# A change to a kernel

A Trainium2 kernel in Tile for eight cores. Each change is traced through the code before it is run; then its result is given, and at the end why.

## The inputs

From the reference program:

~~~python
D_MODEL = 1024
BATCH = 1
SEQ = 128
DEPTH = 2
DEC_BATCH = 1
DEC_SEQ = 256
PAST_LEN = 128
GRID_W = 64
HEAD_DIM = 64
D_ATT = D_MODEL // 2
D_CMLP = D_MODEL // 4
D_CONV = D_MODEL - D_ATT - D_CMLP
D_MIX = D_ATT + D_CMLP + D_CONV
H_ATT = D_ATT // HEAD_DIM
H_CMLP = D_CMLP // HEAD_DIM
CHUNK = 128
CONV_W = 3
NA_KH = 8
NA_KW = 16
NA_QB = 16
NA_KB = 32
D_IN = 3 * D_ATT + 2 * D_CMLP + 3 * D_CONV
D_FF = 2816
N_EXPERTS = 8
TOP_K = 2
N_MOD = 6
EPS = 1e-6
NEG_INF = -1e30
N_DENSE = (DEPTH + 1) // 2
N_MOE = DEPTH // 2
kernel_name = "hybrid_natten_gmlp_shortconv_dit_step"
_drawn_inputs = setup_float32
def setup_float32(seed: int = 0) -> dict:
    key = jax.random.key(0)
    ks = jax.random.split(key, 24)
    nrm = lambda k, shape, s: jax.random.normal(k, shape, jnp.float32) * s
    cache_shape = (DEC_BATCH, DEPTH, PAST_LEN, H_ATT, HEAD_DIM)
    return {
        'x_prompt': nrm(ks[0], (BATCH, SEQ, D_MODEL), 1.0),
        'x_sample': nrm(ks[1], (DEC_BATCH, DEC_SEQ, D_MODEL), 1.0),
        'cache_k': nrm(ks[2], cache_shape, 1.0),
        'cache_v': nrm(ks[3], cache_shape, 1.0),
        'c': nrm(ks[4], (DEC_BATCH, D_MODEL), 1.0),
        'c_ctx': nrm(ks[5], (D_MODEL,), 1.0),
        'w_ada': nrm(ks[6], (DEPTH, D_MODEL, N_MOD * D_MODEL), 0.5 * D_MODEL ** -0.5),
        'b_ada': nrm(ks[7], (DEPTH, N_MOD * D_MODEL), 0.01),
        'norm_g': 1.0 + nrm(ks[8], (DEPTH, 4, D_MODEL), 0.01),
        'w_in': nrm(ks[9], (DEPTH, D_MODEL, D_IN), D_MODEL ** -0.5),
        'w_out': nrm(ks[10], (DEPTH, D_MIX, D_MODEL), D_MIX ** -0.5),
        'rpb': nrm(ks[11], (DEPTH, H_ATT, 2 * NA_KH - 1, 2 * NA_KW - 1), 0.1),
        'g_v': 1.0 + nrm(ks[12], (DEPTH, D_CMLP), 0.01),
        'w_s': nrm(ks[13], (DEPTH, H_CMLP, CHUNK, CHUNK), CHUNK ** -0.5),
        'b_s': 1.0 + nrm(ks[14], (DEPTH, H_CMLP, CHUNK), 0.01),
        'w_conv': nrm(ks[15], (DEPTH, D_CONV, CONV_W), CONV_W ** -0.5),
        'w_ffn_gu': nrm(ks[16], (N_DENSE, D_MODEL, 2 * D_FF), D_MODEL ** -0.5),
        'w_ffn_d': nrm(ks[17], (N_DENSE, D_FF, D_MODEL), D_FF ** -0.5),
        'w_router': nrm(ks[18], (N_MOE, D_MODEL, N_EXPERTS), D_MODEL ** -0.5),
        'w_moe_gu': nrm(ks[19], (N_MOE, N_EXPERTS, D_MODEL, 2 * D_FF), D_MODEL ** -0.5),
        'w_moe_d': nrm(ks[20], (N_MOE, N_EXPERTS, D_FF, D_MODEL), D_FF ** -0.5),
    }
def setup_float32(seed=0):
    import zlib
    import numpy as np
    out = dict(_drawn_inputs(seed))
    spreads = {}
    factors = {'rpb': 200.0,
     'g_v': 141.561,
     'b_s': 200.0,
     'cache_k': 8.0,
     'cache_v': 5.527,
     'norm_g': 2.875}
    for name, (base, spread) in spreads.items():
        noise = np.random.default_rng([zlib.crc32(name.encode()), seed]).standard_normal(out[name].shape)
        drawn = base * np.exp(spread * noise) if base else spread * noise
        out[name] = __import__('jax').numpy.asarray(drawn.astype(out[name].dtype))
    for name, factor in factors.items():
        out[name] = (out[name] * factor).astype(out[name].dtype)
    return out
def setup_inputs():
    return {k: jnp.asarray(v).astype(jnp.bfloat16) for k, v in setup_float32(0).items()}
~~~

## The kernel

This version passes the check below. Parts that the changes do not touch are left out, as marked.

~~~python
import numpy as np
import ml_dtypes
import concourse.bass as bass
from concourse import mybir
BF = mybir.dt.bfloat16
F32 = mybir.dt.float32
I32 = mybir.dt.int32
ALU = mybir.AluOpType
AF = mybir.ActivationFunctionType
AX = mybir.AxisListType
GROUPS = [list(range(8))]
ALL = ("core_a", "core_b", "hbm")
PAIR = ("core_a", "core_b")
EPS = 1e-6
def input_shard_spec():
    return {
        "cache_k": (None, None, None, ALL, None),
        "cache_v": (None, None, None, ALL, None),
        "c": (None, ALL),
        "c_ctx": (ALL,),
        "w_ada": (None, ALL, None),
        "rpb": (None, ALL, None, None),
# ... lines 23 to 28 left out
def _window_mask():
    c = np.arange(64)
    start = np.clip(c - 8, 0, 48)
    valid = (c[None, :] >= start[:, None]) & (c[None, :] < start[:, None] + 16)
    m = np.where(valid, 0.0, -1e30).astype(np.float32)
    return np.tile(m, (2, 4)).astype(ml_dtypes.bfloat16)
def kernel(tc, ins, outs):
    nc = tc.nc
    V, S, G, T, SP = nc.vector, nc.scalar, nc.gpsimd, nc.tensor, nc.sync
    W = 384
    SYNC = mybir.DependencyInfo(mybir.DependencyClass.Sync, mybir.DependencyReason.DATA)
# ... lines 40 to 42 left out
    iota_d = nc.inline_tensor(np.tile(np.arange(1, W + 1), (128, 1)).astype(np.float16))
    tab_d = nc.inline_tensor(np.concatenate([np.eye(8), np.tile(7 - np.arange(8), (8, 1)), np.tile(np.arange(8), (8, 1))], 1).astype(np.float32))
    scr = [nc.dram_tensor(f"toep{l}", [64, 7, 128], BF) for l in range(2)]
# ... lines 46 to 52 left out
    ):
        psp = [psum_main]
        def ps(shape, dt=F32):
            n = int(np.prod(shape[1:]))
            full = psp[0].tile([128, 512 if dt == F32 else 1024], dt, name="ps", tag="ps")
            v = full[: shape[0], :n]
            if len(shape) == 3:
                v = v.rearrange("p (a b) -> p a b", a=shape[1])
            elif len(shape) == 4:
                v = v.rearrange("p (a b c) -> p a b c", a=shape[1], b=shape[2])
            return v
        def kt(shape, dt, name, tag=None):
            return keep.tile(shape, dt, name=name, tag=tag or name)
# ... lines 66 to 88 left out
        V.memset(mhalf[:], -0.5)
        pad = kt([64, 2, 7, 128], BF, "pad", tag="fs")
        G.memset(pad[:], 0.0)
        zp = [kt([32, 388], BF, f"zp{l}", tag="zp") for l in range(1)][0]
        V.memset(zp[:], 0.0)
        def table(func):
            S.activation(dmy[:, 1:2], dmy[:, 0:1], func)
        craw = kt([128, 2], BF, "craw")
        S.dma_start(out=craw[:, 0:1], in_=ins["c_ctx"][:].rearrange("(p o) -> p o", o=1))
        table(AF.Silu)
        wada = {}
        def load_ada(l, j):
            t = ring.tile([128, 2048], BF, name="w", tag="w")
            d = SP.dma_start(out=t[:], in_=ins["w_ada"][l, :, j * 2048:(j + 1) * 2048])
            wada[l, j] = t
            return d
# ... lines 105 to 117 left out
        SP.dma_start(out=stg1[:], in_=ins["b_ada"][:, :].rearrange("l (n p) -> (l n) p", p=128))
        SP.dma_start(out=stg2[:], in_=ins["norm_g"][:, :, :].rearrange("l f (n p) -> (l f n) p", p=128))
        for l in range(2):
            SP.dma_start(out=pad[:, l, :, 48:79],
                         in_=ins["rpb"][l, 0:1, 4:11, :].broadcast_to([64, 7, 31]))
        def after(dma, send):
            tc.add_manual_dep(dma.ins, send, SYNC, reason="keep the DMA engines free for the exchange")
        def load_win(l, dep, mid=lambda: None):
            t = tmp.tile([128, 8, 352], BF, name="win", tag="win", bufs=1)
            w = ins["w_in"]
            offs = [(1024, 64, 224), (1792, 32, 288), (1536, 32, 320), (0, 64, 0), (512, 64, 64), (2048, 32, 128),
                    (2304, 32, 160), (2560, 32, 192)]
            for i, (src, n, dst) in enumerate(offs):
                d = SP.dma_start(out=t[:, :, dst:dst + n],
                                 in_=w[l, :, bass.ds(pid * n + src, n)].rearrange("(k p) c -> p k c", p=128))
                if i == 0 and dep:
                    after(d, dep)
                if i == 4:
                    mid()
            return t
        def load_wout(l, dep=None, js=(0, 1, 2, 3)):
            ts = []
            w = ins["w_out"]
            for j in js:
                t = ring.tile([128, 2, 1024], BF, name="w", tag="w")
                d = SP.dma_start(out=t[0:64], in_=w[l, 128 * j:128 * j + 128, :].rearrange("(r p) n -> p r n", p=64))
                if j == js[0] and dep:
                    after(d, dep)
                SP.dma_start(out=t[64:96], in_=w[l, 512 + 64 * j:512 + 64 * j + 64, :].rearrange("(r p) n -> p r n", p=32))
                SP.dma_start(out=t[96:128], in_=w[l, 768 + 64 * j:768 + 64 * j + 64, :].rearrange("(r p) n -> p r n", p=32))
                ts.append(t)
            return ts
        moe_w = []
        am1w = kt([128, 2, 8, 256], BF, "am1w", tag="am1")
        ex_id = [pid]
        NF = (12, 10)
        def moe_tile(j):
            if j < 2:
                return am1w[:, j]
            if j == 12:
                return kt([128, 2, 1024], BF, "wx", tag="fs")
            if j == 13:
                return hall[:].rearrange("p a b c -> p (a b c)")[:, 0:2048].rearrange("p (k c) -> p k c", k=2)
            if j == 14:
                ahead.append(ring.tile([128, 8, 256], BF, name="w", tag="w"))
            if j == 18:
                return ahead[0]
            return ring.tile([128, 8, 256] if is_up(j) else [128, 2, 1024], BF, name="w", tag="w")
        def is_up(j):
            return j < 12 or 18 <= j < 28
        ahead = []
        moe_h = [0]
        def load_moe(n, dep=None):
            gu, wd = ins["w_moe_gu"], ins["w_moe_d"]
            for i in range(n):
                j, h = moe_h[0] // 2, moe_h[0] % 2
                moe_h[0] += 1
                if h == 0:
                    moe_w.append(moe_tile(j))
                t = moe_w[j]
                e, i2 = j // 18, j % 18
                if is_up(j):
                    c = e * 1536 + (i2 // 2) * 256 + (i2 % 2) * 2816
                    d = SP.dma_start(out=t[:, 4 * h:4 * h + 4, :],
                                     in_=gu[0, bass.ds(ex_id[e], 1), 512 * h:512 * h + 512, c:c + 256].rearrange("e (k p) c -> p (e k) c", p=128))
                else:
                    r = e * 1536 + (i2 - NF[e]) * 256 + 128 * h
                    d = SP.dma_start(out=t[:, h, :], in_=wd[0, bass.ds(ex_id[e], 1), r:r + 128, :].rearrange("e p n -> p (e n)"))
                if i == 0 and dep:
                    after(d, dep)
        def w_up(e, f):
            b, h = e * 18 + f // 2 * 2, (f % 2) * 128
            return moe_w[b][:, :, h:h + 128], moe_w[b + 1][:, :, h:h + 128]
        def w_down(e, f):
            return moe_w[e * 18 + NF[e] + f // 2][:, f % 2, :]
        wsr = kt([128, 2, 128], BF, "wsr")
        ckr = kt([128, 2, 64], BF, "ckr")
        cv2 = kt([128, 2, 64], BF, "cv2")
        cv = [cv2[:, l, :] for l in range(2)]
        gvb2 = kt([128, 2, 32], BF, "gvb2")
        gvb = [gvb2[:, l, :] for l in range(2)]
        bsr2 = kt([1, 2, 384], BF, "bsr2")
        bsr = [bsr2[:, l, :] for l in range(2)]
        wcv = kt([32, 2, 3], BF, "wcv")
        mask = kt([128, 256], BF, "mask")
# ... lines 203 to 209 left out
        def load_toep(l, eng=SP):
            for h in range(2):
                for t in range(2):
                    src = bass.AP(scr[l], (3 - 2 * t - h) * 128 + 63, [[7 * 128 - 1, 64], [128, 4], [1, 64]])
                    eng.dma_start(out=toep2[h * 64:h * 64 + 64, l, t, :].rearrange("p (a b) -> p a b", a=4), in_=src)
        def mask_toep(l):
            G.tensor_tensor(toep2[:, l], toep2[:, l], mask[:].unsqueeze(1).broadcast_to([128, 2, 256]), ALU.add)
        def load_params_a():
            for l in range(2):
                SP.dma_start(out=scr[l][:, :, :], in_=pad[:, l])
            SP.dma_start(out=ckr[:], in_=ins["cache_k"][0, :, :, 0, :].rearrange("l t d -> t l d"))
            SP.dma_start(out=mask[:], in_=mask_d[:, :])
        def load_params_b():
            load_toep(0)
            load_ada(0, 1)
            SP.dma_start(out=wcv[:], in_=ins["w_conv"][:, :, :].rearrange("l c j -> c l j"))
            SP.dma_start(out=wsr[:], in_=ins["w_s"][:, 0].rearrange("l p q -> p l q"))
            SP.dma_start(out=gvb2[:], in_=ins["g_v"][:, :].unsqueeze(0).broadcast_to([128, 2, 32]))
            load_ada(0, 2)
            SP.dma_start(out=cv2[:], in_=ins["cache_v"][0, :, :, 0, :].rearrange("l t d -> t l d"))
            for l in range(2):
                SP.dma_start(out=bsr2[:, l, :].rearrange("p (c q) -> p c q", c=3), in_=ins["b_s"][l, 0:1, :].unsqueeze(1).broadcast_to([1, 3, 128]))
            SP.dma_start(out=xo[0:16, :], in_=ins["x_prompt"][0, bass.ds(pid * 16, 16), :])
            SP.dma_start(out=xo[16:48, :], in_=ins["x_sample"][0, bass.ds(pid * 32, 32), :])
        def load_moe_params():
            SP.dma_start(out=tri[:], in_=tri_d[:, :])
            SP.dma_start(out=iot[:], in_=iota_d[:, :])
            SP.dma_start(out=own[:], in_=tab_d[bass.ds(pid, 1), :].broadcast_to([128, 24]))
            SP.dma_start(out=wrr[:], in_=ins["w_router"][0].rearrange("(k p) e -> p k e", p=128))
        def warm(n):
            p = ps([128, 512])
            for _ in range(n):
                T.matmul(p, lhsT=ones, rhs=wide[:], start=True, stop=True)
        with tc.collective(replica_groups=GROUPS, shared_outs=[b[:] for b in shared], sems=28) as cc:
            semi = iter(range(28))
            def send(dst, src, pat, kind="repeat"):
                sem = cc.sems[next(semi)]
                inc = cc.remote_dma_broadcast_einops(dst, src, remote_sem=sem, **{kind: pat})
                cc.wait_inc(sem, inc, acquire=[dst])
                return cc.last_trigger.ins.name
            warm(8)
            chl = kt([128, 4], BF, "chl")
            V.tensor_copy(chl[:, 0:2], csil[:])
            ec = V.tensor_tensor(chl[:, 2:4], csil[:], chl[:, 0:2], ALU.subtract).ins.name
            mod = [kt([128, 6, 8, 2], F32, f"mod{l}") for l in range(2)]
            def ada_part(l, j, msend, off):
                p = ps([128, 16, 4])
                w = wada[l, j]
                for n in range(16):
                    T.matmul(p[:, n, :], lhsT=w[:, n * 128:(n + 1) * 128], rhs=chl[:], start=True, stop=True)
                return V.tensor_reduce(msend[:, off:off + 32].rearrange("p (n s) -> p n s", s=2),
                                p.rearrange("p n (h s) -> p n s h", h=2), AX.X, ALU.add)
            def ada_sum(l, i0, i1, recv):
                n = (i1 - i0) * 16
                mv = mod[l][:, i0:i1].rearrange("p i d s -> p (i d s)")
                V.tensor_reduce(mv, recv[:].rearrange("p r f -> p f r"), AX.X, ALU.add)
                bv = bT[:, l * 48 + i0 * 8:l * 48 + i1 * 8]
                V.tensor_tensor(mod[l][:, i0:i1].rearrange("p i d s -> p (i d) s"),
                                mod[l][:, i0:i1].rearrange("p i d s -> p (i d) s"),
                                bv.unsqueeze(2).broadcast_to([128, n // 2, 2]), ALU.add)
            m0s = kt([128, 32], F32, "m0s")
            e0 = ada_part(0, 0, m0s, 0).ins.name
# ... lines 272 to 279 left out
            rx = kt([128, 3], F32, "rx")
            warm(7)
            bT = kt([128, 96], F32, "bT")
            p = ps([128, 96], BF)
# ... lines 284 to 291 left out
            def root_recip(out, mean, scale=1.0):
                S.activation(out, mean, AF.Abs_reciprocal_sqrt, bias=epst[:mean.shape[0]], scale=scale)
            def rsqrt_mean(out, in_, scale, n):
                t = tmp.tile([128, 3], F32, name="rsm", tag="rsm")
                V.tensor_scalar(t[:in_.shape[0], :n], in_, scale, EPS, ALU.mult, ALU.add)
                G.tensor_tensor(out, t[:in_.shape[0], :n], mhalf[:in_.shape[0], :n], ALU.pow)
            ada_sum(0, 0, 2, m0r)
# ... lines 299 to 302 left out
            def gb(l, f):
                return gT[:, l, f, :].unsqueeze(2).broadcast_to([128, 8, 2])
            V.scalar_tensor_tensor(Am[0][:], mod[0][:, 1], 1.0, gb(0, 0), ALU.add, ALU.mult)
            root_recip(rx[:], ss[:], 1.0 / 1024)
            dx = kt([128, 3, 2, 128], BF, "dx")
            for t in range(3):
                S.activation(dx[:, t, 0, :], ident[:], AF.Copy, scale=rx[:, t:t + 1])
                V.scalar_tensor_tensor(dx[:, t, 1, :], ident[:], rx[:, t:t + 1], dx[:, t, 0, :], ALU.mult, ALU.subtract)
            warm(6)
            pxn = [ps([128, 384]) for _ in range(8)]
            for k in range(8):
# ... lines 314 to 317 left out
            for k in range(8):
                p = pxn[k]
                for s_, a, b in ((0, 0, 128), (1, 128, 384)):
                    if k % 2:
                        S.activation(hT0[:, k, a:b], p[:, a:b], AF.Identity, scale=Am[0][:, k, s_:s_ + 1], bias=mod[0][:, 0, k, s_:s_ + 1])
                    else:
                        V.tensor_scalar(hT0[:, k, a:b], p[:, a:b], Am[0][:, k, s_:s_ + 1], mod[0][:, 0, k, s_:s_ + 1], ALU.mult, ALU.add)
            table(AF.Gelu_apprx_tanh)
            mask_toep(0)
# ... lines 327 to 332 left out
            def trans_k(l):
                p = ps([64, 128], BF)
                T.transpose(p, ckr[:, l, :], ident[:])
                V.tensor_copy(kcT[l][:], p)
            def trans_w(l):
                p = ps([128, 128], BF)
                T.transpose(p, wsr[:, l, :], ident[:])
                V.tensor_copy(wsT[l][:], p)
            def conv_diag(l):
                for j in range(3):
                    V.tensor_scalar(dw[l][:, j, :], ident[0:32, 0:32], wcf[:, l, j:j + 1], None, ALU.mult)
            def mix_params(l):
                V.scalar_tensor_tensor(Af[l][:], mod[l][:, 4], 1.0, gb(l, 2), ALU.add, ALU.mult)
                V.tensor_tensor(Gm[l][:], mod[l][:, 2], gb(l, 1), ALU.mult)
                V.tensor_tensor(Gf[l][:], mod[l][:, 5], gb(l, 3), ALU.mult)
            def split(fn):
                for s, a, b in ((0, 0, 16), (1, 16, 48)):
                    last = fn(s, slice(a, b))
                return last
            def mulvec(out, in_, vec):
                split(lambda s, c: V.tensor_tensor(out[:, :, c], in_[:, :, c], vec[:, :, s:s + 1].broadcast_to([128, 8, c.stop - c.start]), ALU.mult))
            def sum_sq(src):
                sq = tmp.tile([128, 8, 48], BF, name="sq", tag="sq", bufs=1)
                S.activation(sq[:], src, AF.Square)
                return sq
            def rms_col(sq):
                pc = ps([48, 1])
                for k in range(8):
                    T.matmul(pc, lhsT=sq[:, k, :], rhs=onem[:, 0:1], start=k == 0, stop=k == 7)
                r = tmp.tile([48, 1], F32, name="rr", tag="rr")
                root_recip(r[:], pc)
                return r
            def rms_wide(sq):
                pr = ps([128, 48])
                for k in range(8):
                    T.matmul(pr, lhsT=onem[:], rhs=sq[:, k, :], start=k == 0, stop=k == 7)
                r = tmp.tile([128, 48], F32, name="rw", tag="rw")
                S.activation(r[:], pr, AF.Abs_reciprocal_sqrt, bias=epst[:])
                return lambda n=8: r[:].unsqueeze(1).broadcast_to([128, n, 48])
            def gated(out, sq, pieces, vec, done=lambda k0, k1: None):
                for emit, k0, k1 in pieces:
                    y = emit(k0, k1)
                    S.activation(sq[:, k0:k1], y, AF.Square)
                    split(lambda s, c: V.tensor_tensor(out[:, k0:k1, c], y[:, :, c],
                                                       vec[:, k0:k1, s:s + 1].broadcast_to([128, k1 - k0, c.stop - c.start]), ALU.mult))
                    done(k0, k1)
            def residual(pieces, Gvec):
                sq = tmp.tile([128, 8, 48], BF, name="sq", tag="sq", bufs=1)
                yg = tmp.tile([128, 8, 48], F32, name="e0", tag="e0")
                gated(yg, sq, pieces, Gvec)
                warm(1)
                r = rms_wide(sq)
                warm(4)
                V.tensor_tensor(yg[:], yg[:], r(), ALU.mult)
                V.tensor_tensor(xT[:], xT[:], yg[:], ALU.add)
            def spread(dst, vec):
                for s_, a, b in ((0, 0, 16), (1, 16, 48)):
                    G.tensor_copy(dst[:, :, a:b], vec[:, :, s_:s_ + 1].broadcast_to([128, 8, b - a]))
            def prenorm(Avec, shx, out, nwarm):
                sq = sum_sq(xT[:])
                warm(1)
                xa = tmp.tile([128, 8, 48], F32, name="e0", tag="e0")
                mulvec(xa, xT, Avec)
                r = rms_wide(sq)
                warm(nwarm)
                for h in range(2):
                    k = slice(4 * h, 4 * h + 4)
                    V.tensor_tensor(xa[:, k], xa[:, k], r(4), ALU.mult)
                    d = V.tensor_tensor(out[:, k], xa[:, k], shx[:, k], ALU.add)
                    send(hall[:, :, k, :], out[:, k, :], "R p k t -> S p R k t")
                return d.ins.name
            def blk(ap, off, n):
                return ap[:, off:off + n].rearrange("p (r t) -> p r t", r=8)
            nat = ((0, 16, 0, 128, 1), (16, 48, 128, 256, 131))
            def mixer(l, h, win, wo, hooks):
                regs = ((0, 0, 128), (1, 128, 256))
                def proj(*groups):
# ... lines 410 to 416 left out
                    for p, (c0, m) in zip(outp, groups):
                        T.matmul(p, lhsT=zrow[:, 0:m], rhs=wide[0:1, 0:384], start=True, stop=False)
                    for k in range(8):
                        for p, (c0, m) in zip(outp, groups):
                            for s, o, n in regs:
                                T.matmul(p[:, o:o + n], lhsT=win[:, k, c0:c0 + m], rhs=h(k, s), start=False, stop=k == 7 and s == 1)
                    return outp
                if l:
# ... lines 425 to 427 left out
                vmT = tmp.tile([32, 384], F32, name="vmT", tag="vmT", bufs=1)
                V.tensor_copy(vmT[:], pV[64:96])
                uG = tmp.tile([32, 384], F32, name="uG", tag="uG", bufs=1)
# ... lines 431 to 439 left out
                kT = tmp.tile([64, 384], BF, name="kT", tag="kT", bufs=1)
                qT = tmp.tile([64, 384], BF, name="qT", tag="qT", bufs=1)
                gvm = tmp.tile([128, 3, 32], F32, name="gvm", tag="gvm")
                sqv = tmp.tile([128, 3, 32], F32, name="sqv", tag="sqv")
# ... lines 444 to 449 left out
                vT = tmp.tile([64, 384], BF, name="vT", tag="vT", bufs=1)
# ... lines 451 to 459 left out
                for t in range(2):
                    T.matmul(pSs[t][:, 0:256], lhsT=ident[:], rhs=toep[l][t], start=True, stop=False)
                for t in range(2):
                    q = qT[:, 128 + 128 * t:256 + 128 * t]
                    pS = pSs[t]
                    T.matmul(pS[:, 0:256], lhsT=q, rhs=kT[:, 128:384], start=False, stop=True)
                    T.matmul(pS[:, 256:384], lhsT=q, rhs=kcT[l][:], start=True, stop=True)
                pS = ps([128, 128])
                T.matmul(pS, lhsT=qT[:, 0:128], rhs=kT[:, 0:128], start=True, stop=True)
                pR = ps([128, 3, 64], BF)
                for t in range(3):
                    T.transpose(pR[:, t, :], vT[:, t * 128:(t + 1) * 128], ident[0:64, 0:64])
                vr = tmp.tile([128, 3, 64], BF, name="vr", tag="vr", bufs=1)
# ... lines 473 to 475 left out
                cgs = tmp.tile([32, 384], F32, name="cgs", tag="cgs", bufs=1)
                V.tensor_copy(cgs[:], pB[32:64])
                warm(2)
                P, sm, rs, dg, nm, PT = [], [], [], [], [], []
                rv = tmp.tile([128, 3], F32, name="rv", tag="rv")
                gvg = tmp.tile([128, 3, 32], F32, name="gvg", tag="gvg")
                for i, (pS, nk, vals, off) in enumerate(jobs):
                    nm.append(tmp.tile([128, 1], F32, name="nm", tag=f"nm{i}"))
                    V.tensor_reduce(nm[i][:], pS, AX.X, ALU.max, negate=True)
                    P.append(tmp.tile([128, nk * 128], BF, name="P", tag=f"P{i}", bufs=1))
                    sm.append(tmp.tile([128, 1], F32, name="sm", tag=f"sm{i}"))
                    rs.append(tmp.tile([128, 1], F32, name="rs", tag=f"rs{i}"))
                    dg.append(tmp.tile([128, 128], BF, name="dg", tag=f"dg{i}", bufs=1))
                    PT.append(tmp.tile([128, nk, 128], BF, name="PT", tag=f"PT{i}", bufs=1))
                    S.activation(P[i][:], pS, AF.Exp, bias=nm[i][:], accum_out=sm[i][:])
                    if i == 0:
                        st = tmp.tile([128, 3], F32, name="st", tag="st")
                        V.tensor_reduce(st[:], ssr[l][:].rearrange("p r f -> p f r"), AX.X, ALU.add)
                        rsqrt_mean(rv[:], st[:], 1.0 / 256, 3)
                        V.tensor_tensor(gvg[:], gvm[:], gvb[l].unsqueeze(1).broadcast_to([128, 3, 32]), ALU.mult)
                vmf = tmp.tile([128, 3, 32], F32, name="vmf", tag="vmf")
                vmh = tmp.tile([128, 3, 32], BF, name="vmh", tag="vmh")
                vml = tmp.tile([128, 3, 32], BF, name="vml", tag="vml")
                rvb = rv[:].unsqueeze(2).broadcast_to([128, 3, 32])
                G.tensor_tensor(vmf[:], gvg[:], rvb, ALU.mult)
                def norm(i):
                    V.reciprocal(rs[i][:], sm[i][:])
                    V.tensor_scalar(dg[i][:], ident[:], rs[i][:], None, ALU.mult)
                pPs = {}
                def p_t(i):
                    nk = jobs[i][1]
                    pPs[i] = ps([128, nk, 128])
                    for j in range(nk):
                        T.matmul(pPs[i][:, j, :], lhsT=P[i][:, j * 128:(j + 1) * 128], rhs=dg[i][:], start=True, stop=True)
                def p_v(i):
                    pS, nk, vals, off = jobs[i]
                    for j in range(nk):
                        T.matmul(pO[:, off:off + 128], lhsT=vals[j], rhs=PT[i][:, j, :], start=j == 0, stop=j == nk - 1)
                pM = ps([32, 384])
                T.matmul(pM, lhsT=ones[0:1, 0:32], rhs=bsr[l], start=True, stop=False)
                V.tensor_copy(vr[:], pR)
                norm(0)
# ... lines 518 to 522 left out
                if l == 0:
                    trans_w(0)
                warm(4)
                p_t(0)
                S.copy(PT[0][:], pPs[0])
# ... lines 528 to 532 left out
                bgs = tmp.tile([32, 384], F32, name="bgs", tag="bgs", bufs=1)
                S.copy(bgs[:], pB[0:32])
                warm(1)
                for t in range(3):
                    T.matmul(pM[:, t * 128:(t + 1) * 128], lhsT=vmh[:, t, :], rhs=wsT[l][:], start=False, stop=False)
                pY = ps([32, 384])
                for off, o, n in ((0, 0, 128), (128, 130, 256)):
                    for j in range(3):
                        T.matmul(pY[:, off:off + n], lhsT=dw[l][:, j, :], rhs=zp[:, o + j:o + j + n], start=j == 0, stop=j == 2)
                for t in range(3):
                    T.matmul(pM[:, t * 128:(t + 1) * 128], lhsT=vml[:, t, :], rhs=wsT[l][:], start=False, stop=t == 2)
                oT = tmp.tile([128, 8, 48], BF, name="oT", tag="oT", bufs=1)
                for a, b, off, n, o in nat:
# ... lines 546 to 559 left out
                table(AF.Abs_reciprocal_sqrt)
                warm(1 if l else 4)
                def w_out(k0, k1):
                    p = ps([128, k1 - k0, 48])
                    for n in range(k0, k1):
                        for r in range(8):
                            T.matmul(p[:, n - k0, :], lhsT=wo[r // 2][:, r % 2, n * 128:(n + 1) * 128], rhs=orecv[:, r, :], start=r == 0, stop=r == 7)
                    return p
                residual([(w_out, 0, 4), (w_out, 4, 8)], Gm[l])
            fs = kt([128, 8, 8, 48], BF, "fs")
            kvs = kt([128, 2, 128], BF, "kvs")
            def send_f(n, fs):
                a, b = {3: (0, 4), 6: (4, 7), 7: (7, 8)}[n]
                return send(frecv[:].rearrange("p r (k t) -> p r k t", k=8)[:, :, a:b, :], fs[:, :, a:b, :], "R p S k t -> S p R k t", "rearrange")
            def reduce_f(k0, k1):
                p = ps([128, k1 - k0, 48])
                for a, b in ((0, 4), (4, 7), (7, 8)):
                    if k0 <= a < k1:
                        for r in range(8):
                            T.matmul(p[:, a - k0:b - k0, :], lhsT=ident[:], rhs=frecv[:, r, a * 48:b * 48].rearrange("p (k t) -> p k t", t=48), start=r == 0, stop=r == 7)
                return p
            f_pieces = [(reduce_f, 0, 4), (reduce_f, 4, 8)]
            wts = {}
            def l0_ssr(e):
                wts["wo0"] = load_wout(0, e)
                wo0.extend(wts["wo0"])
            def l0_o(e):
# ... lines 587 to 590 left out
                for j in range(4):
                    t = ring.tile([128, 2, 704], BF, name="w", tag="w")
                    for h in range(2):
                        d = SP.dma_start(out=t[:, :, h * 352:h * 352 + 352],
                                         in_=ins["w_ffn_gu"][0, 256 * j:256 * j + 256, bass.ds(pid * 352 + h * 2816, 352)].rearrange("(k p) c -> p k c", p=128))
                        if j == 0 and h == 0:
                            after(d, e)
                    wts["wgu"].append(t)
                wfd = []
                t = ring.tile([128, 2, 1024], BF, name="w", tag="w")
                (SP.dma_start(out=t[:], in_=ins["w_ffn_d"][0, 0:256, :].rearrange("(k p) n -> p k n", p=128)))
                wfd.append(t)
                t = ring.tile([128, 2, 1024], BF, name="w", tag="w")
                SP.dma_start(out=t[0:96, 0, :], in_=ins["w_ffn_d"][0, 256:352, :])
                wfd.append(t)
                wts["wfd"] = wfd
                load_moe(1)
                p = ps([128, 8, 48], BF)
                for k in range(8):
# ... lines 610 to 633 left out
            conv_diag(1)
            warm(2)
            aT = tmp.tile([128, 3, 384], BF, name="aTf", tag="aTf", bufs=1)
            for f in range(3):
                m = 128 if f < 2 else 96
                pg = ps([128, 8, 48])
                pu = ps([128, 8, 48])
                for ks in ((0, 4), (4, 8)) if f == 0 else ((0, 8),):
                    for p, c in ((pg, 0), (pu, 352)):
                        for k in range(*ks):
                            T.matmul(p[:m], lhsT=wgu[k // 2][:, k % 2, c + f * 128:c + f * 128 + m], rhs=hall[:, :, k, :], start=k == 0, stop=k == 7)
                g = kt([128, W], F32, f"gf{f}", tag=f"gt{f}")
                S.activation(g[:m], pg[:m].rearrange("p a b -> p (a b)"), AF.Silu)
                V.tensor_tensor(aT[:m, f, :], g[:m], pu[:m].rearrange("p a b -> p (a b)"), ALU.mult)
            table(AF.Abs_reciprocal_sqrt)
            for j in range(3):
                ada_part(1, j, m2s, 32 * j)
            send(m2r[:], m2s[:], "R p f -> S p R f")
            for n in range(8):
                p = ps([128, 8, 48])
                for f in range(3):
                    m = 128 if f < 2 else 96
                    T.matmul(p, lhsT=wfd[f // 2][:m, f % 2, n * 128:(n + 1) * 128], rhs=aT[:m, f, :], start=f == 0, stop=f == 2)
                e = (V.tensor_copy if n % 2 else S.copy)(fs[:, :, n, :], p).ins.name
                if n in (3, 6, 7):
                    send_f(n, fs)
            wo1.extend(load_wout(1, e, (2, 3)))
            load_moe(4)
            ada_sum(1, 0, 6, m2r)
            V.scalar_tensor_tensor(Am[1][:], mod[1][:, 1], 1.0, gb(1, 0), ALU.add, ALU.mult)
            mix_params(1)
            mask_toep(1)
            shb = kt([128, 8, 48], F32, "shb")
            ctab = kt([48, 8], F32, "ctab")
            V.tensor_copy(wrf[:], wrr[:])
            shx1 = kt([128, 8, 48], F32, "shx1", tag="shx")
            spread(shx1, mod[1][:, 0])
            spread(shb, mod[1][:, 3])
            warm(9)
            residual(f_pieces, Gf[0])
            hs1 = kt([128, 8, 48], BF, "hs1")
            e = prenorm(Am[1], shx1, hs1, 8)
            table(AF.Gelu_apprx_tanh)
            p = ps([48, 8])
            for k in range(8):
                T.matmul(p, lhsT=shb[:, k, :], rhs=wrf[:, k, :], start=k == 0, stop=k == 7)
            V.tensor_copy(ctab[:], p)
            load_moe(7, e)
            def l1_ssr(e):
                load_moe(8, e)
            def l1_o(e):
                load_moe(11, e)
            mixer(1, lambda k, s: hall[:, :, k, 16:48] if s else hall[:, :, k, 0:16], win1, wo1, {"ssr": l1_ssr, "o": l1_o})
            pus = [ps([128, 512]) for i in range(3)]
            gts = [kt([128, W], F32, f"gm{i}", tag=f"gt{i}") for i in range(3)]
            for i in range(3):
                G.memset(gts[i][:], 0.0)
                S.copy(pus[i][:, 0:W], gts[i][:])
            xa = tmp.tile([128, 8, 48], F32, name="e0", tag="e0")
            sq = sum_sq(xT[:])
            mulvec(xa, xT, Af[1])
            pr = rms_wide(sq)
            r = rms_col(sq)
            table(AF.Exp)
            pL = ps([48, 8])
            for k in range(8):
                T.matmul(pL, lhsT=xa[:, k, :], rhs=wrf[:, k, :], start=k == 0, stop=k == 7)
            xb = tmp.tile([128, 8, 48], F32, name="e0", tag="e0")
            V.tensor_tensor(xb[:], xa[:], pr(), ALU.mult)
            hb = kt([128, 8, 48], BF, "hb")
            V.tensor_tensor(hb[:], xb[:], shb[:], ALU.add)
            xtok = kt([48, 1024], F32, "xtok")
            px = [ps([48, 512]) for _ in range(2)]
            def xtok_t(a, b):
                for k in range(a, b):
                    T.matmul(px[k // 4][:, k % 4 * 128:k % 4 * 128 + 128], lhsT=xT[:, k, :], rhs=identF[:], start=True, stop=True)
            xtok_t(0, 2)
            lg = tmp.tile([48, 8], F32, name="lg", tag="lg")
            V.scalar_tensor_tensor(lg[:], pL, r[:], ctab[:], ALU.mult, ALU.add)
            top = tmp.tile([48, 8], F32, name="top", tag="top")
            V.max(top[:], lg[:])
            nm1 = tmp.tile([48, 1], F32, name="nm1", tag="nm1")
            V.tensor_scalar(nm1[:], top[:, 0:1], -1.0, None, ALU.mult)
            ex = tmp.tile([48, 8], F32, name="ex", tag="ex")
            S.activation(ex[:], lg[:], AF.Exp, bias=nm1[:])
            rsend = kt([48, 1024], BF, "rsend", tag="rsend")
            gsend = kt([48, 8, 9], BF, "gsend")
            pt = [ps([48, 512], BF) for _ in range(2)]
            for k in range(8):
                T.transpose(pt[k // 4][:, k % 4 * 128:k % 4 * 128 + 128], hb[:, k, :], ident[:])
            S.copy(rsend[:, 0:512], pt[0])
            S.copy(rsend[:, 512:1024], pt[1])
            sel = tmp.tile([48, 8], F32, name="sel", tag="sel")
            den = tmp.tile([48, 1], F32, name="den", tag="den")
# ... lines 728 to 746 left out
            cc.wait_inc(sem, inc, acquire=[rows[:]])
            load_moe(36 - moe_h[0], first)
            m01 = kt([128, 3, 9], BF, "m01")
            V.tensor_scalar(m01[:], grecv[:], 0.0, None, ALU.is_gt)
# ... lines 751 to 753 left out
            for b in range(3):
                for c in range(b):
                    T.matmul(pP[:, b, :], lhsT=ones, rhs=m01[:, c, :], start=c == 0, stop=False)
                T.matmul(pP[:, b, :], lhsT=tri[:], rhs=m01[:, b, :], start=b == 0, stop=True)
            warm(4)
            cnt = kt([1, 3], I32, "cnt")
            cf = kt([1, 4], F32, "cf")
            V.tensor_scalar(cnt[:, 0:1], pP[0:1, 3, 0:1], 1.0, None, ALU.max)
            q1 = kt([128, 3, 9], F32, "q1")
            V.scalar_tensor_tensor(q1[:], pP[:, 0:3, :], 1.0, m01[:], ALU.add, ALU.mult)
            oneh = kt([128, 2, 3, W], BF, "oneh", tag="b1")
            def width(x):
                for eng in (T, S, V):
                    n = eng.value_load(cnt[0:1, x:x + 1])
                    eng.move_shape([eng.shape_register(x)], [[(1, n), (0, 1), (0, 1), (0, 1)]])
# ... lines 769 to 773 left out
            key = kt([128, 8], F32, "key")
            V.scalar_tensor_tensor(key[:], cn[:, 1:9], 8.0, own[:, 8:16], ALU.mult, ALU.add)
            gt8 = kt([128, 8, 8], F32, "gt8")
            V.tensor_tensor(gt8[:], key[:].unsqueeze(1).broadcast_to([128, 8, 8]), key[:].unsqueeze(2).broadcast_to([128, 8, 8]), ALU.is_gt)
            rank = kt([128, 8], F32, "rank")
            V.tensor_reduce(rank[:], gt8[:], AX.X, ALU.add)
            rc = kt([128, 1], F32, "rc")
            V.scalar_tensor_tensor(key[:], rank[:], 1.0, own[:, 0:8], ALU.mult, ALU.mult, accum_out=rc[:])
            V.tensor_scalar(rc[:], rc[:], -1.0, 7.0, ALU.mult, ALU.add)
            ph = kt([128, 8], F32, "ph")
            V.tensor_scalar(ph[:], rank[:], rc[:], None, ALU.is_equal)
# ... lines 785 to 788 left out
            ex_id.append(SP.value_load(cnt[0:1, 2:3], min_val=0, max_val=7))
            load_moe(30)
            phb = ph[:].unsqueeze(1).broadcast_to([128, 3, 8])
            pick = kt([128, 3, 8], F32, "pick")
            qe = kt([128, 3], F32, "qe")
            def slots_e1():
                V.tensor_tensor(pick[:], q1[:, :, 1:9], phb, ALU.mult)
                V.tensor_reduce(qe[:], pick[:], AX.X, ALU.add)
                for r in range(3):
                    V.tensor_scalar(oneh[:, 1, r, :], iot[:], qe[:, r:r + 1], None, ALU.is_equal)
            def dy(eng, ap, reg):
                return ap.shape_from_register(eng.shape_register(reg))
            def copy_dy(i, out, in_, reg):
                if i % 2:
                    return V.tensor_copy(dy(V, out, reg), dy(V, in_, reg))
                else:
                    return S.activation(dy(S, out, reg), dy(S, in_, reg), AF.Copy)
            warm(1)
            he = [kt([128, 8, W], BF, f"he{e}", tag=("b0", "b2")[e]) for e in range(2)]
            def gather(e, k):
                p = ps([128, W])
                for r in range(3):
                    T.matmul(dy(T, p, e), lhsT=rows[:, r, k * 128:(k + 1) * 128], rhs=dy(T, oneh[:, e, r, :], e), start=r == 0, stop=r == 2)
                copy_dy(k if e else 0, he[e][:, k, :], p, e)
            for k in range(8):
                gather(0, k)
# ... lines 815 to 819 left out
            G.tensor_scalar(wid[:, 2:3], cf[:, 2:3], 256.0, 127.0, ALU.is_gt, ALU.mult)
            G.tensor_scalar(wid[:, 0:3], wid[:, 0:3], 1.0, None, ALU.add)
            for x in range(2):
                G.tensor_scalar(cfs[:, x], cf[:, 0:2], 128.0 + 128 * x, 128.0, ALU.is_gt, ALU.mult)
            G.tensor_tensor(cfs[:, 0], cfs[:, 0], cfs[:, 1], ALU.add)
            G.tensor_scalar(wid[:, 3:5], cfs[:, 0], 128.0, None, ALU.add)
            ohT = tmp.tile([128, 2, 3, 384], BF, name="ohT", tag="win", bufs=1)
            gf = kt([128, 2, 3], F32, "gf")
            def gate_map(e):
                if e == 0:
                    V.tensor_copy(gf[:, 0], grecv[:, :, 0])
                    V.tensor_tensor(pick[:], grecv[:, :, 1:9], phb, ALU.mult)
                    V.tensor_reduce(gf[:, 1], pick[:], AX.X, ALU.add)
                for r in range(3):
                    G.tensor_scalar(oneh[:, e, r, :], oneh[:, e, r, :], gf[:, e, r:r + 1], None, ALU.mult)
            def slot_map(e, c):
                p = ps([128, 384])
                for r in range(3):
                    rg = 4 if c == 2 else 2 + e
                    a, b = p[:, r * 128:(r + 1) * 128], ident[:]
                    T.matmul(dy(T, a, rg) if c else a, lhsT=oneh[:, e, r, c * 128:(c + 1) * 128], rhs=dy(T, b, rg) if c else b, start=True, stop=True)
                if c:
                    rg = 7 if c == 2 else 5 + e
                    S.activation(dy(S, ohT[:, e, c, :], rg), dy(S, p, rg), AF.Copy)
                else:
                    S.activation(ohT[:, e, c, :], p, AF.Copy)
            am = [kt([128, NF[e], W], BF, f"am_{e}", tag=f"am{e}") for e in range(2)]
            for e in range(2):
                for f in range(NF[e]):
# ... lines 849 to 853 left out
                    for k in range(8):
                        T.matmul(dy(T, pg, e), lhsT=wg[:, k, :], rhs=dy(T, he[e][:, k, :], e), start=k == 0, stop=k == 7)
                    for k in range(8):
                        T.matmul(dy(T, pu, e), lhsT=wu[:, k, :], rhs=dy(T, he[e][:, k, :], e), start=k == 0, stop=k == 7)
                    S.activation(dy(S, g[:], e), dy(S, pg, e), AF.Silu)
                    V.tensor_tensor(am[e][:, f, :], g[:], pu, ALU.mult)
                    if i == 1:
                        slots_e1()
                    if i == 3:
                        width(1)
                    if 4 <= i < 12:
                        gather(1, i - 4)
                    if i in (5, 12):
                        gate_map(i // 12)
                    if 13 <= i < 16 or 18 <= i < 21:
                        slot_map(i // 18, (i - 13) % 5)
                    if i in (9, 10, 11):
                        c = i - 9
                        for eng in (T, S):
                            n = eng.value_load(wid[0:1, c:c + 1])
                            eng.move_shape([eng.shape_register(2 + c), eng.shape_register(5 + c)],
                                           [[(1, n), (0, 1), (0, 1), (0, 1)], [(1, n), (128, 3), (0, 1), (0, 1)]])
                    if i in (12, 14):
                        c = (i - 12) // 2
                        n = S.value_load(wid[0:1, 3 + c:4 + c])
                        S.move_shape([S.shape_register(8 + c)], [[(1, n), (0, 1), (0, 1), (0, 1)]])
            table(AF.Abs_reciprocal_sqrt)
            fT = [kt([128, 8, W], BF, "fT0", tag="b0"), tmp.tile([128, 3, W], BF, name="fT1", tag="aTf", bufs=1)]
            fs2 = kt([128, 8, 8, 48], BF, "fs2", tag="fs")
            fr = [kt([128, 8, 384], BF, "fr0", tag="b1"), kt([128, 3, 384], BF, "fr1", tag="b2")]
            G.memset(fT[0][:], 0.0)
            G.memset(fT[1][:], 0.0)
            G.memset(fr[0][:], 0.0)
            G.memset(fr[1][:], 0.0)
            def down(e, n):
                p = ps([128, W])
                for f in range(NF[e]):
                    T.matmul(dy(T, p, e), lhsT=w_down(e, f)[:, n * 128:(n + 1) * 128], rhs=dy(T, am[e][:, f, :], e), start=f == 0, stop=f == NF[e] - 1)
                return copy_dy(1 if e else n, fT[e][:, n % 3 if e else n, :], p, e).ins.name
            def to_slots(e, n):
                m = n % 3 if e else n
                p = ps([128, 384])
                T.matmul(p[:, 0:128], lhsT=fT[e][:, m, 0:128], rhs=ident[:], start=True, stop=True)
                for c in (1, 2):
                    T.matmul(dy(T, p[:, c * 128:c * 128 + 128], 2 + e if c == 1 else 4), lhsT=fT[e][:, m, c * 128:c * 128 + 128],
                             rhs=dy(T, ident[:], 2 + e if c == 1 else 4), start=True, stop=True)
                S.activation(dy(S, fr[e][:, m, :], 8 + e), dy(S, p, 8 + e), AF.Copy)
            def to_tokens(n):
                p = ps([128, 384])
                m = (n, n % 3)
                for e in range(2):
                    T.matmul(p, lhsT=fr[e][:, m[e], 0:128], rhs=ohT[:, e, 0, :], start=e == 0, stop=False)
                for c in (1, 2):
                    for e in range(2):
                        rg = 5 + e if c == 1 else 7
                        T.matmul(dy(T, p, rg), lhsT=fr[e][:, m[e], c * 128:c * 128 + 128], rhs=dy(T, ohT[:, e, c, :], rg), start=False, stop=c == 2 and e == 1)
                S.activation(fs2[:, :, n, :].rearrange("p s (b t) -> p s b t", b=3), p.rearrange("p (b s t) -> p s b t", b=3, s=8), AF.Copy)
                if n in (3, 6, 7):
                    send_f(n, fs2)
            for n in range(8):
                e = down(0, n)
                if n == 4:
                    send(kvr[:], kvs[:].rearrange("p l f -> p (l f)"), "R p f -> S p R f")
                    after(cc.last_trigger, e)
                    for l in range(2):
                        SP.dma_start(out=outs[2][0, l].rearrange("t h d -> t h d"), in_=kvr[:, :, l * 128:l * 128 + 64])
                        SP.dma_start(out=outs[3][0, l].rearrange("t h d -> t h d"), in_=kvr[:, :, l * 128 + 64:l * 128 + 128])
                if n:
                    to_slots(0, n - 1)
            to_slots(0, 7)
            for n in range(8):
                down(1, n)
                if n:
                    to_slots(1, n - 1)
                if n > 1:
                    to_tokens(n - 2)
            to_slots(1, 7)
            to_tokens(6)
            to_tokens(7)
            warm(5)
            sq = tmp.tile([128, 8, 48], BF, name="sq", tag="sq", bufs=1)
            yb = kt([128, 8, 48], BF, "yb", tag="hb")
            pt = [ps([48, 512], BF) for _ in range(2)]
            def y_rows(k0, k1):
                if k0 == 0:
                    warm(3)
                for k in range(k0, k1):
                    T.transpose(pt[k // 4][:, k % 4 * 128:k % 4 * 128 + 128], yb[:, k, :], ident[:])
            gated(yb, sq, f_pieces, Gf[1], y_rows)
            r = rms_col(sq)
            osend = kt([48, 1024], BF, "osend", tag="rsend")
            for h in range(2):
                c = slice(512 * h, 512 * h + 512)
                V.scalar_tensor_tensor(osend[:, c], pt[h], r[:], xtok[:, c], ALU.mult, ALU.add)
                for b in range(3):
                    sem = cc.sems[next(semi)]
                    inc = cc.remote_dma_broadcast_einops(rows[:, b, c], osend[16 * b:16 * b + 16, c], remote_sem=sem, repeat="R p f -> S (R p) f")
                    cc.wait_inc(sem, inc, acquire=[rows[:, b, c]])
            for h in range(2):
                c = slice(512 * h, 512 * h + 512)
                SP.dma_start(out=outs[0][0][:, c], in_=rows[:, 0, c])
                for b in range(2):
                    (S if b else SP).dma_start(out=outs[1][0].rearrange("(r b t) d -> b r t d", r=8, b=2)[b][:, :, c], in_=rows[:, b + 1, c])
~~~

## The check

Each version is built for the chip and then run in the instruction-level simulator with its race detector on. The run must end, and the outputs must be finite and agree with the reference within bounds. A version can fail by a data race, a semaphore race, a deadlock, NaN or inf, wrong values, a read of memory that it has not written, or a refusal by the build. The simulator fills memory that was never written with NaN and refuses most reads of bytes that still belong to an earlier tile. Tile gives a tile its slot at its first write; tiles of one tag take their slots in the order in which the code first writes them, while other ready work may be reordered; a deadlock over slots is found when the kernel is built. The race detector takes semaphore waits and drains, with what follows from them, as order. Queue order serves between TensorE's matmuls and transposes, except in the row-tile case below; on another engine it does not order a compute instruction's write after an earlier compute instruction's read, whatever the distance. It also counts as data races, when nothing orders them, two engines on one PSUM bank and 32-partition quadrant, reads included; two matmuls from different row tiles of one tiling mode into one bank and quadrant; and two Pool instructions in which different Q7 cores both read or both write the same 16 partitions, the cores being counted from each operand's start partition. A wait on an engine's compute instruction covers its earlier compute instructions. Most reads of SBUF or PSUM bytes last written under another tensor's name are refused, padding included.

## Change 1, to the kernel above

~~~diff
--- before.py
+++ after.py
@@ -154,13 +154,13 @@
         def moe_tile(j):
             if j < 2:
                 return am1w[:, j]
-            if j == 12:
-                return kt([128, 2, 1024], BF, "wx", tag="fs")
+            if j == 18:
+                return kt([128, 8, 256], BF, "wx", tag="fs")
             if j == 13:
                 return hall[:].rearrange("p a b c -> p (a b c)")[:, 0:2048].rearrange("p (k c) -> p k c", k=2)
-            if j == 14:
+            if j == 12:
                 ahead.append(ring.tile([128, 8, 256], BF, name="w", tag="w"))
-            if j == 18:
+            if j == 19:
                 return ahead[0]
             return ring.tile([128, 8, 256] if is_up(j) else [128, 2, 1024], BF, name="w", tag="w")
         def is_up(j):
@@ -682,7 +682,7 @@
             def l1_ssr(e):
                 load_moe(8, e)
             def l1_o(e):
-                load_moe(11, e)
+                load_moe(12, e)
             mixer(1, lambda k, s: hall[:, :, k, 16:48] if s else hall[:, :, k, 0:16], win1, wo1, {"ssr": l1_ssr, "o": l1_o})
             pus = [ps([128, 512]) for i in range(3)]
             gts = [kt([128, W], F32, f"gm{i}", tag=f"gt{i}") for i in range(3)]
@@ -898,18 +898,20 @@
                     T.matmul(dy(T, p[:, c * 128:c * 128 + 128], 2 + e if c == 1 else 4), lhsT=fT[e][:, m, c * 128:c * 128 + 128],
                              rhs=dy(T, ident[:], 2 + e if c == 1 else 4), start=True, stop=True)
                 S.activation(dy(S, fr[e][:, m, :], 8 + e), dy(S, p, 8 + e), AF.Copy)
-            def to_tokens(n):
+            def to_tokens(e, n):
                 p = ps([128, 384])
-                m = (n, n % 3)
-                for e in range(2):
-                    T.matmul(p, lhsT=fr[e][:, m[e], 0:128], rhs=ohT[:, e, 0, :], start=e == 0, stop=False)
+                m = n % 3 if e else n
+                T.matmul(p, lhsT=fr[e][:, m, 0:128], rhs=ohT[:, e, 0, :], start=True, stop=False)
                 for c in (1, 2):
-                    for e in range(2):
-                        rg = 5 + e if c == 1 else 7
-                        T.matmul(dy(T, p, rg), lhsT=fr[e][:, m[e], c * 128:c * 128 + 128], rhs=dy(T, ohT[:, e, c, :], rg), start=False, stop=c == 2 and e == 1)
-                S.activation(fs2[:, :, n, :].rearrange("p s (b t) -> p s b t", b=3), p.rearrange("p (b s t) -> p s b t", b=3, s=8), AF.Copy)
-                if n in (3, 6, 7):
-                    send_f(n, fs2)
+                    rg = 5 + e if c == 1 else 7
+                    T.matmul(dy(T, p, rg), lhsT=fr[e][:, m, c * 128:c * 128 + 128], rhs=dy(T, ohT[:, e, c, :], rg), start=False, stop=c == 2)
+                out, pv = fs2[:, :, n, :].rearrange("p s (b t) -> p s b t", b=3), p.rearrange("p (b s t) -> p s b t", b=3, s=8)
+                if e:
+                    V.tensor_tensor(out, out, pv, ALU.add)
+                    if n in (3, 6, 7):
+                        send_f(n, fs2)
+                else:
+                    S.activation(out, pv, AF.Copy)
             for n in range(8):
                 e = down(0, n)
                 if n == 4:
@@ -920,17 +922,21 @@
                         SP.dma_start(out=outs[3][0, l].rearrange("t h d -> t h d"), in_=kvr[:, :, l * 128 + 64:l * 128 + 128])
                 if n:
                     to_slots(0, n - 1)
+                if n > 1:
+                    to_tokens(0, n - 2)
             to_slots(0, 7)
+            to_tokens(0, 6)
+            to_tokens(0, 7)
             for n in range(8):
                 down(1, n)
                 if n:
                     to_slots(1, n - 1)
                 if n > 1:
-                    to_tokens(n - 2)
+                    to_tokens(1, n - 2)
             to_slots(1, 7)
-            to_tokens(6)
-            to_tokens(7)
-            warm(5)
+            to_tokens(1, 6)
+            to_tokens(1, 7)
+            warm(2)
             sq = tmp.tile([128, 8, 48], BF, name="sq", tag="sq", bufs=1)
             yb = kt([128, 8, 48], BF, "yb", tag="hb")
             pt = [ps([48, 512], BF) for _ in range(2)]
~~~

### Trace

1. The diff, in order.
   - `moe_tile`: weight tile 12 leaves tag "fs" for the ring, and tile 18 takes "wx" in tag "fs" with shape [128, 8, 256]. The `ahead` call moves from j = 14 to j = 12, and its use from j = 18 to j = 19.
   - `l1_o`: 12 half-loads instead of 11.
   - `to_tokens(e, n)`: one PSUM tile per expert. Expert 0 is copied by ScalarE to `fs2`; expert 1 is added by VectorE in place. `send_f` sits in the expert 1 branch.
   - Loops: `to_tokens(0, n - 2)` joins the expert 0 loop, 6 and 7 follow it, and the expert 1 calls gain an index.
   - `warm(5)` becomes `warm(2)`.

2. Half-load counts. The calls give 1, 4, 7, 8, so `moe_h` is 1, 5, 12, 20. The `l1_o` call now takes indices 20 to 31, which is j = 10 to 15 with both halves of 15. `load_moe(36 - moe_h[0], first)` loads 4 halves, 32 to 35, j = 16 and 17. `load_moe(30)` loads 36 to 65, j = 18 to 32. Expert 1 has 10 up tiles (18 to 27) and 5 down tiles (28 to 32), so 33 tiles in all. Index 36 uses `ex_id[1]`, appended just before `load_moe(30)`. The counts agree.

3. Does each index still name the right matrix? `w_down(0, f)` reads `moe_w[12 + f // 2]`, tiles 12 to 17; tile 12 is [128, 2, 1024] from the ring, because `is_up(12)` is false. Tile 13 is still `hall`. `w_up(1, 0)` reads `moe_w[18]` and `moe_w[19]`: 18 is `wx` [128, 8, 256], filled by `t[:, 4 * h:4 * h + 4, :]` for h = 0 and 1, with column start 1536 (gate). Tile 19 is `ahead[0]`, appended at j = 12, so it exists; its column start is 1536 + 2816 (up). Correct.

4. Tag "fs". `wx` takes 8 × 256 × 2 = 4096 B, and `fs` and `fs2` take 8 × 8 × 48 × 2 = 6144 B, so the slot does not grow. First writes run pad, `fs`, `wx` (index 36), `fs2` (`to_tokens(0, 0)`). Would `fs2` meet a live `wx`? `wx` is read only by the matmuls of expert 1 with f = 0 and 1, issued before any `down`. Tile's release makes the ScalarE write wait for them, and they need nothing from `fs2`. Had `wx` still held tile 12, `down(0, 7)` would come after the first `fs2` write in the code while `fs2` waited for it; the move to tile 18 removes that cycle. `fs` itself was last read by the layer 0 sends, far before index 36.

5. Ring order. First writes before the change: 2 to 11, 14, 15, 16, 17, 18, 19 and on. After: 2 to 11, 12, 14, 15, 16, 17, 19 and on. From tile 19 the position is 15 in both, counting tile 2 as 0. The early `tile()` call for `ahead` reserves nothing, since the slot is given at first write.

6. Can the ring deadlock? The declared ring size is in left-out lines, so both readings are tried.
   - Slots in turn: position q waits for q − B. The last up tile of expert 1, tile 27, is at 23. Formerly position 10 was tile 14, which `down(0, 7)` frees after all up work, so the earlier version needed B of at least 14. With B = 14, position 23 now waits for position 9, tile 11, read in expert 0's up phase. Positions 24 to 28 (tiles 28 to 32) wait at worst for 10 to 14, tiles 12 and 14 to 17, freed by `down(0, 7)`. `down(0, n)` needs none of 28 to 32.
   - Any free slot: five ring slots, not four, are pinned until `down(0, 7)`, while the up tiles recycle the rest in pairs. The FFN phase already holds four `wgu` tiles and two `wfd` tiles together, plus layer 1 `wout` tiles and MoE prefetches, so slots remain.

7. Could the extra ring tile in `l1_o` stall SP harmfully? It now holds tiles 2 to 12, 14 and 15 beside the four `wo1` tiles, one more than before. If SP blocks there, it waits for `wo1` readers, the `w_out` matmuls, which need `orecv`. The hook's placement (lines 546 to 559) is left out, but `after(dma, send)` takes the name of a send, and `load_moe(12, e)` depends on that, so the exchange is already issued. Nothing shown that `w_out` needs is a later SP load. No cycle is shown.

8. `hall` for tile 13: indices 26 and 27 are both in `l1_o` before and after, so its overwrite keeps its place after the layer 1 projections.

9. PSUM in `to_tokens`. For each expert, the first matmul writes all 384 columns with `start=True`, which clears the bits of its bank and sets those columns. The c = 1 and c = 2 matmuls accumulate with registers `5 + e` and 7. The first to last sequence is one bank and one group; no other group opens in that tile. Each p is fully written before reading, however small the dynamic widths. The `stop` now falls on c = 2 of each expert; the Trainium skill's PSUM page says the last flag has no effect on the data.

10. Inputs of the moved expert 0 reads. `slot_map` runs for i = 13, 14, 15 with e = 0 and writes `ohT[:, 0, c, :]` with full width, register 5, register 7: the same ones that `to_tokens` reads with. For e = 1, i = 18 to 20 uses full width, 6, 7; they match too. The TensorE registers are set at i = 9 to 11, before any `down`.
    `fr[0]` was memset whole, then written per n by `to_slots`. At n = 2 the calls are `to_slots(0, 1)` and `to_tokens(0, 0)`; at n = 7, slots 6 and tokens 5; then slots 7 and tokens 6, 7. Every row precedes its reader. For expert 1, row n % 3 is reused after three steps; at n = 4, `to_slots(1, 3)` rewrites row 0, read by `to_tokens(1, 0)` at n = 2. Tile orders that write after the read.

11. Is the new VectorE add legal? `V.tensor_tensor(out, out, pv, ALU.add)` has one bf16 SBUF input and one fp32 PSUM input, which keeps the skill's limit of one PSUM tensor input in "PSUM — Partial Sum Buffer". The shapes are [128, 8, 3, 16] on all three. `pv` has three free dims with steps 16, 128, 1, and each operand has three step/count pairs beside the partition; the skill's scalar operand page names three 3-D patterns for this instruction. The output is SBUF, so the narrow PSUM write rule is not touched. It is an elementwise add, not a reduction into bf16.

12. Who writes `fs2` before VectorE reads it? `to_tokens(0, n)` writes 8 × 48 elements of slice n for every n from 0 to 7, under the name `fs2`, before any e = 1 call. Input and output are the same addresses in the same order; `tensor_tensor` has no two-port mode that splits the stream. The cross-engine read after write, ScalarE to VectorE, is a Tile dependency.

13. Sends. With e = 1, n = 3 sends slices 0 to 3, n = 6 sends 4 to 6, n = 7 sends slice 7, each after its adds. Three sends are made as before, so the 28-semaphore count is unchanged, and `kvr` still follows `down(0, 4)`. No expert 0 call sends.

14. Values. Each slot result is the sum of two expert terms as before. The expert 0 term is now rounded to bf16 before the add, one more rounding of about 2^-9 relative, the size of the rounding already made on `fs2`. `warm(2)` only issues fewer dummy matmuls into a private tile.

15. Weighing. No fault was met. The riskiest new access is the first `fs2` write by `to_tokens(0, 0)` while expert 0's down matmuls still run; it closes on `if j == 18: return kt([128, 8, 256], BF, "wx", tag="fs")`, whose readers finish before them. The residual doubt is the unprinted ring size and the extra rounding. The forecast is a pass.

Verdict before the run: it passes the check (chance of passing: 87 in 100).

### Result

The version passed the check.

## Why change 1 passed

A near version deadlocked:

~~~text
concourse.bass_interp.DeadlockException: Deadlock detected!
Tile fs2_2348 (needed by I-2411, InstActivation from kernel.py::914) is waiting for a slot of tag 'fs' of pool 'keep' (bufs=1); all of that tag's slots are held by wx_1370.
If the tiles on a line above must be live at the same time, raise bufs= for their tag or give some of them another tag.
Core 0, ins I-2430, InstActivation from kernel.py::900 deadlocked waiting for instruction I-2411, InstActivation from kernel.py::914 to start in instruction I-2430
Core 0, ins I-2435, InstActivation from kernel.py::914 deadlocked waiting for instruction I-2430, InstActivation from kernel.py::900 to start in instruction I-2435
[cut]
~~~

From that version to this one:

~~~diff
--- before.py
+++ after.py
@@ -155,11 +155,11 @@
             if j < 2:
                 return am1w[:, j]
-            if j == 12:
-                return kt([128, 2, 1024], BF, "wx", tag="fs")
+            if j == 18:
+                return kt([128, 8, 256], BF, "wx", tag="fs")
             if j == 13:
                 return hall[:].rearrange("p a b c -> p (a b c)")[:, 0:2048].rearrange("p (k c) -> p k c", k=2)
-            if j == 14:
+            if j == 12:
                 ahead.append(ring.tile([128, 8, 256], BF, name="w", tag="w"))
-            if j == 18:
+            if j == 19:
                 return ahead[0]
             return ring.tile([128, 8, 256] if is_up(j) else [128, 2, 1024], BF, name="w", tag="w")
~~~

The most exposed place is the first write of `fs2`. In the kernel before the change every `to_tokens` call stood in the expert 1 loop or after it, so after `down(0, 7)`. Now `to_tokens(0, 0)` runs at n = 2 of expert 0's down loop, while `down(0, 3)` to `down(0, 7)` are still to come. `fs2` shares tag "fs", one slot, with `wx`.

The line that keeps it right is `if j == 18: return kt([128, 8, 256], BF, "wx", tag="fs")`. `w_up(1, 0)` and `w_up(1, 1)` read `moe_w[18]`, so the last readers of `wx` are up matmuls, written before any `down`.

The near version kept tile 12 there through `if j == 12`. `w_down(0, 0)` and `w_down(0, 1)` read `moe_w[12]` in every `down(0, n)` up to n = 7. Its message names `fs2_2348` waiting for the slot "held by wx_1370". It also says I-2430 waits for I-2411, the activation that needs `fs2`. I-2430 is likely the `to_slots` copy on the same ScalarE queue. Later `to_tokens` matmuls need the `fr[0]` rows that those blocked copies would write, and the remaining `down` matmuls stand behind them on TensorE, so `wx` cannot be released.

The rule comes from the task's statement and the message: a slot passes on only after its holder's last reader, and no such reader may depend on the new tile's first write.

On a chip. No chip run of this version is shown, and a pass in the simulator leaves that open.

The trace in hindsight. The forecast was right. Step 4 decided it: it put the readers of `wx` before every `down` and described the cycle with tile 12 that the near version's message reports.

Step 7 is false where it says `after(dma, send)` "takes the name of a send": the parameter is called `send`, but `prenorm` returns the name of a `V.tensor_tensor`, and `load_moe(7, e)` passes it on. What `e` is in `l1_o` stands in left-out lines, so "the exchange is already issued" was a guess.

Step 6 rested on the unprinted ring size. It also counts MoE prefetches among the ring tiles that the FFN phase holds, but `load_moe(1)` fills tile 0, which lies in `am1w`, and `load_moe(4)` is written after that phase. The pass settles that the ring does not deadlock in the build with five down tiles of expert 0 in it, and, in the simulator, that the extra bf16 rounding of step 14 stays within the check.

To carry over. When a change moves a tile's first write earlier in a tag with one slot, list the last readers of the tile that holds the slot and check that none is written after the new first write and depends on it.
